# A change to a kernel

A Trainium2 kernel in Tile. Each change is traced through the code before it is run; then its result is given, and at the end why.

## The inputs

From the reference program:

~~~python
D_MODEL = 1024
BATCH = 1
SEQ = 128
DEPTH = 1
DEC_BATCH = 1
DEC_SEQ = 512
PAST_LEN = 128
GRID_W = 64
MLA_HEADS = 8
QK_NOPE = 128
QK_ROPE = 64
V_HEAD = 128
Q_LORA = 256
KV_LORA = 256
ROPE_BASE = 10000.0
ATTN_BLOCK = 128
SSD_HEADS = 16
SSD_HEADDIM = 64
SSD_INNER = SSD_HEADS * SSD_HEADDIM
SSD_GROUPS = 4
SSD_STATE = 64
SSD_CONV = 3
SSD_CHUNK = 128
SSD_CONV_DIM = SSD_INNER + 2 * SSD_GROUPS * SSD_STATE
D_FF = 2816
FFN_CONV = 3
EPS = 1e-6
IN_SPLITS = (Q_LORA, KV_LORA, QK_ROPE, SSD_INNER, SSD_INNER, SSD_GROUPS * SSD_STATE,
             SSD_GROUPS * SSD_STATE, 2 * SSD_HEADS, D_MODEL, D_MODEL)
IN_COLS = Q_LORA + KV_LORA + QK_ROPE + 2 * SSD_INNER + 2 * SSD_GROUPS * SSD_STATE + 2 * SSD_HEADS + 2 * D_MODEL
kernel_name = "hybrid_mla_ssd_convffn_diffusion_step"
~~~

The reference program's inputs, by name, type and shape:

~~~text
x_prompt: float32 [1, 128, 1024]
x_sample: float32 [1, 512, 1024]
c: float32 [1, 1024]
cache_ckv: float32 [1, 1, 128, 256]
cache_krope: float32 [1, 1, 128, 64]
state_ssd: float32 [1, 1, 2, 16, 64, 64]
c_ctx: float32 [1024]
w_ada: float32 [1, 1024, 6144]
b_ada: float32 [1, 6144]
norm_attn_g: float32 [1, 1024]
w_in: float32 [1, 1024, 5216]
q_norm_g: float32 [1, 256]
kv_norm_g: float32 [1, 256]
w_uq: float32 [1, 256, 1536]
w_ukv: float32 [1, 256, 2048]
w_o_mla: float32 [1, 1024, 1024]
ssd_conv_w: float32 [1, 3, 1536]
ssd_conv_b: float32 [1, 1536]
ssd_dt_bias: float32 [1, 2, 16]
ssd_A_log: float32 [1, 2, 16]
ssd_D: float32 [1, 16]
ssd_norm_g: float32 [1, 1024]
w_o_ssd: float32 [1, 1024, 1024]
w_out: float32 [1, 1024, 1024]
norm_ffn_g: float32 [1, 1024]
w_up: float32 [1, 1024, 5632]
ffn_conv_w: float32 [1, 3, 5632]
ffn_conv_b: float32 [1, 5632]
w_down: float32 [1, 2816, 1024]
final_norm_g: float32 [1024]
~~~

## The kernel

This version passes the check below.

~~~python
import math
from contextlib import ExitStack
import numpy as np
import concourse.bass as bass
import concourse.tile as tile
from concourse import mybir
from concourse._compat import with_exitstack
F32 = mybir.dt.float32
F32R = mybir.dt.float32r
AF = mybir.ActivationFunctionType
ALU = mybir.AluOpType
AX = mybir.AxisListType
D = 1024
NP = 128
NS = 512
T = NP + NS
CTX = 128
KD = D // 128
H = 8
HP = H // 2
SH = 16
NG = 4
NC = T // 128
DFF = 2816
NF = DFF // 128
HALF = 384
GRID_W = 64
EPS = 1e-6
RAW = 4
WARM = 40
WARM2 = 8
ROWS = 8
NR1 = 4
SCALE = 1.0 / math.sqrt(192)
L0 = 512 - HALF
V_GATT, V_GFFN, V_GFIN, V_BADA = 0, 8, 16, 24
V_GQ, V_GKV, V_GSSD, V_DSSD = 72, 74, 76, 84
V_CW, V_CB = 92, 128
V_FW, V_FB = 140, 272
V_DTB, V_ALOG, V_EPS, V_END = 316, 348, 380, 381
@with_exitstack
def trunk_kernel(ctx: ExitStack, tc: tile.TileContext, a: dict):
    nc = tc.nc
    PE, ACT, DVE, POOL = nc.tensor, nc.scalar, nc.vector, nc.gpsimd
    cp = ctx.enter_context(tc.tile_pool(name="cp", bufs=1))
    ws = ctx.enter_context(tc.tile_pool(name="ws", bufs=2))
    pg = ctx.enter_context(tc.tile_pool(name="pg", bufs=21))
    pp = ctx.enter_context(tc.tile_pool(name="pp", bufs=2, space=bass.MemoryType.PSUM))
    uid = [0]
    def nm(s):
        uid[0] += 1
        return f"{s}{uid[0]}"
    def page(dt=F32, pool=None):
        return (pool or pg).tile([128, T], dt, tag="pgr", name=nm("pg"))
    def stage():
        return pg.tile([128, T], F32, tag="stg", name=nm("st"), bufs=2)
    def big():
        return pp.tile([128, 1024], F32, tag="big", name=nm("big"), bufs=2)
    def small():
        return pp.tile([128, 512], F32, tag="sm", name=nm("sm"), bufs=4)
    def f(x):
        return x.bitcast(F32)
    def sub(eng, out, x, hi):
        eng.tensor_tensor(out, x, f(hi), ALU.subtract)
    def split(hi, lo, src, eng=None):
        ACT.copy(hi, src)
        sub(eng or DVE, lo, src, hi)
    wn = [0]
    def wpair(pool=None, bufs=2):
        p = pool or ws
        return (
            p.tile([128, 1024], F32R, tag="whi", name=nm("whi"), bufs=bufs),
            p.tile([128, 1024], F32R, tag="wlo", name=nm("wlo"), bufs=bufs),
        )
    def wload(src, n, eng=None, pair=None):
        raw = ws.tile([128, 1024], F32, tag="raw", name=nm("raw"), bufs=RAW)
        nc.sync.dma_start(raw[:, :n], src)
        hi, lo = pair or wpair()
        split(hi[:, :n], lo[:, :n], raw[:, :n], eng or POOL)
        return hi, lo
    def mm3(outs, hi, lo, rhs, first, last):
        plan = [(hi, rhs[0]), (hi, rhs[1]), (lo, rhs[0])]
        for i, (w, r) in enumerate(plan):
            for o, s in outs:
                PE.matmul(o, w, r[:, s], start=first and i == 0, stop=last and i == 2)
    def halves(ps):
        return [(ps[:, L0:512], slice(0, HALF)), (ps[:, 512 : 512 + T - HALF], slice(HALF, T))]
    def mid(ps):
        return ps[:, L0 : L0 + T]
    GROUPS = ((0, slice(0, NP)), (1, slice(NP, T)))
    cv = cp.tile([128, KD, 2], F32)
    nc.scalar.dma_start(cv, a["cvec"])
    vec = cp.tile([128, V_END], F32)
    cons = cp.tile([128, 6 * 128], F32)
    ident, ones, le, ge, gt, lt = (cons[:, i * 128 : (i + 1) * 128] for i in range(6))
    gtr = cp.tile([128, 128], F32R)
    ltr = cp.tile([128, 128], F32R)
    eps = vec[:, V_EPS : V_EPS + 1]
    mod = cp.tile([128, 48, 2], F32)
    a1 = cp.tile([128, 8, 2], F32)
    a2 = cp.tile([128, 8, 2], F32)
    def sumsq(sqs, c):
        ps = small()
        for i in range((c.stop - c.start) // 128):
            o = c.start + i * 128
            for n, sq in enumerate(sqs):
                PE.matmul(ps[:, i : i + 1], sq[:, o : o + 128], ones[:, 0:1], start=n == 0, stop=n == len(sqs) - 1)
        return ps
    def rstd_cols(ps, n, nt):
        st = ws.tile([128, 8], F32, tag="rst", name=nm("rst"), bufs=2)[:, 0:nt]
        ACT.activation(st, ps[:, 0:nt], AF.Sqrt, bias=eps, scale=1.0 / n)
        DVE.reciprocal(st, st)
        return st
    def diag(dg, st):
        for i in range(st.shape[1]):
            DVE.tensor_scalar(dg[:, i * 128 : (i + 1) * 128], ident, st[:, i : i + 1], None, ALU.mult)
    def rstd_rows(ps, n, c):
        w = c.stop - c.start
        dg = ws.tile([128, HALF], F32, tag="dg", name=nm("dg"), bufs=1)[:, 0:w]
        diag(dg, rstd_cols(ps, n, w // 128))
        rp = small()[:, 0:w]
        PE.matmul(rp, ones, dg, start=True, stop=True)
        return rp
    dummy = cp.tile([128, 1], F32)
    def sqrt_table(x):
        ACT.activation(dummy, x[:, 0:1], AF.Sqrt)
    PARTS = (slice(0, HALF), slice(HALF, T))
    def rstd_full(sq, n, out, dg):
        st = rstd_cols(sumsq([sq], slice(0, T)), n, NC)
        diag(dg, st)
        for c in PARTS:
            rp = small()[:, 0 : c.stop - c.start]
            PE.matmul(rp, ones, dg[:, c], start=True, stop=True)
            ACT.copy(out[:, c], rp)
    def add_sq(acc, x, sq):
        ACT.activation(sq, x, AF.Square)
        if acc is not None:
            POOL.tensor_tensor(sq, sq, acc, ALU.add)
        return sq
    def ada_mm(js, raws=None):
        n = len(js)
        ps = small()
        for i, j in enumerate(js):
            raw = raws[i] if raws else ws.tile([128, 1024], F32, tag="raw", name=nm("raw"), bufs=RAW)
            nc.sync.dma_start(raw, a["w_ada"][j])
            for s in range(2):
                for g in range(4):
                    k = 2 * g + s
                    PE.matmul(
                        ps[32 * g : 32 * g + 32, i * 128 : (i + 1) * 128],
                        cs[:, k, :],
                        raw[:, k * 128 : (k + 1) * 128],
                        start=s == 0,
                        stop=s == 1,
                        tile_position=(0, 32 * g),
                    )
        sb = raw[:, 0 : n * 128]
        ACT.copy(sb, ps[:, 0 : n * 128])
        return ps, sb
    def ada_sum(js, ps, sb):
        n = len(js)
        pt = ps[:, 256 : 256 + n * 128]
        for i in range(n):
            c = slice(i * 128, (i + 1) * 128)
            PE.transpose(pt[:, c], sb[:, c], ident)
        st = ws.tile([128, 2, 2], F32, tag="adast", name=nm("adast"), bufs=2)
        DVE.tensor_reduce(st[:, 0:n, :], pt.rearrange("p (i g r) -> p i r g", g=4, r=32)[:, :, 0:2, :], AX.X, ALU.add)
        for i, j in enumerate(js):
            DVE.tensor_scalar(mod[:, j, :], st[:, i, :], vec[:, V_BADA + j : V_BADA + j + 1], None, ALU.add)
    def ada_rows(tiles, tile, nraw):
        crow = []
        for r in range(2):
            t = tile("crow", 2)
            nc.sync.dma_start(t, a["crow"][r : r + 1, :].to_broadcast([128, D]))
            ACT.activation(t, t, AF.Silu)
            crow.append(t)
        left = list(tiles)
        def step(after):
            j = left.pop(0)
            raw = tile("araw", nraw)
            nc.sync.dma_start(raw, a["w_adar"][j - 16])
            with tc.issue_after(after.ins):
                for r in range(2):
                    out = raw if r else tile("junk", 1)
                    DVE.scalar_tensor_tensor(out, raw, 1.0, crow[r], ALU.mult, ALU.mult, accum_out=mod[:, j, r : r + 1])
                DVE.tensor_scalar(mod[:, j, :], mod[:, j, :], vec[:, V_BADA + j : V_BADA + j + 1], None, ALU.add)
        return step
    def scale_col(out, sc, g):
        DVE.tensor_scalar(out, sc, 1.0, vec[:, g : g + 1], ALU.add, ALU.mult)
    def modulate(xn, acol, sh, hi, lo, eng):
        for r, s in GROUPS:
            DVE.tensor_scalar(xn[:, s], xn[:, s], acol[:, r : r + 1], sh[:, r : r + 1], ALU.mult, ALU.add)
        ACT.copy(hi, xn)
        sub(eng, lo, xn, hi)
    xn = []
    sqp = ctx.enter_context(ExitStack())
    tmp = sqp.enter_context(tc.tile_pool(name="tmp", bufs=3))
    warm = tmp.tile([128, 512], F32R, name="warm", bufs=1)
    wps = small()
    def warm_up(n):
        for _ in range(n):
            PE.matmul(wps, warm[:, 0:128], warm, start=True, stop=True)
    def ada_h(k):
        js = (8 + k, k)
        parts[k] = (js, *ada_mm(js, [tmp.tile([128, 1024], F32, tag="araw", name=nm("araw"), bufs=8) for _ in range(2)]))
    def ada_col(k):
        if k < ROWS:
            ada_sum(*parts.pop(k))
        scale_col(a1[:, k, :], mod[:, 8 + k, :], V_GATT + k)
    def make_h(k):
        (POOL if k in (3, 5) else DVE).tensor_tensor(xn[k], xn[k], r, ALU.mult)
        hi, lo = page(F32R), page(F32R)
        modulate(xn[k], a1[:, k, :], mod[:, k, :], hi, lo, POOL if k in (1, 3, 5) else DVE)
        hT.append((hi, lo))
    def first_raw(src, n):
        raw = ws.tile([128, 1024], F32, tag="raw", name=nm("raw"), bufs=RAW)[:, 0:n]
        nc.sync.dma_start(raw, src)
        return [t[:, 0:n] for t in wpair(tmp, 3)] + [raw]
    def first_split(w):
        split(w[0], w[1], w[2], POOL)
    parts = {}
    hT = []
    kv = [page(), page()]
    krdt = cp.tile([128, T], F32)
    cs = cp.tile([128, KD, 32], F32)
    r = tmp.tile([128, T], F32, tag="r", name="r0", bufs=2)
    dg = tmp.tile([128, T], F32, tag="r", name="dg0", bufs=2)
    with tc.manual_schedule(engines={PE.engine, ACT.engine, DVE.engine, nc.sync.engine}):
        DVE.memset(f(warm), 0.0)
        DVE.memset(cs, 0.0)
        ACT.activation(cs[:, :, 0:2], cv, AF.Silu)
        sqrt_table(cs[:, 0, 2:])
        warm_up(WARM)
        for k in range(KD):
            t = page()
            nc.sync.dma_start(t, a["xT"][k])
            xn.append(t)
        nc.sync.dma_start(vec, a["vecs"])
        nc.sync.dma_start(cons, a["consts"])
        sqs = []
        for k in range(KD):
            sq = tmp.tile([128, T], F32, tag="sq", name=nm("sq"), bufs=5)
            ACT.activation(sq, xn[k], AF.Square)
            sqs.append(sq)
            if k == 3:
                POOL.tensor_tensor(sq, sq, sqs[2], ALU.add)
            elif k != 2 and k:
                DVE.tensor_tensor(sqs[0], sqs[0], sq, ALU.add)
            if k == 6:
                DVE.tensor_tensor(sqs[0], sqs[0], sqs[3], ALU.add)
        st = rstd_cols(sumsq([sqs[0]], slice(0, T)), D, NC)
        diag(dg, st)
        ada_h(0)
        first = [first_raw(a["w_ckv"][0], 1024)]
        first_split(first[0])
        first.append(first_raw(a["w_ckv"][1], 1024))
        first.append(first_raw(a["w_krdt"], 768))
        for c in PARTS:
            rp = small()[:, 0 : c.stop - c.start]
            PE.matmul(rp, ones, dg[:, c], start=True, stop=True)
            ACT.copy(r[:, c], rp)
        first_split(first[1])
        ada_col(0)
        make_h(0)
        first_split(first[2])
        outs3 = [halves(big()), halves(big()), [(small()[:, 0:HALF], slice(0, HALF)), (small()[:, 0 : T - HALF], slice(HALF, T))]]
        ada_h(1)
        warm_up(WARM2)
        ada_col(1)
        make_h(1)
        for k in range(KD):
            if k + 2 < ROWS:
                ada_h(k + 2)
            for (hi, lo, _), outs in zip(first, outs3):
                m = hi.shape[1] // KD
                s = slice(k * m, (k + 1) * m)
                mm3([(o[:m], c) for o, c in outs], hi[:, s], lo[:, s], hT[k], k == 0, k == KD - 1)
            if k + 2 < KD:
                ada_col(k + 2)
                make_h(k + 2)
    for dst, outs in zip(kv + [krdt[:96]], outs3):
        for o, c in outs:
            ACT.copy(dst[:, c], o[: dst.shape[0]])
    ACT.copy(gtr, gt)
    ACT.copy(ltr, lt)
    sqp.close()
    def proj(src, n=128, m=128):
        hi, lo = wload(src, KD * m)
        ps = big()
        for k in range(KD):
            s = slice(k * m, (k + 1) * m)
            outs = [(o[:m], c) for o, c in halves(ps)]
            mm3(outs, hi[:, s], lo[:, s], hT[k], k == 0, k == KD - 1)
        return ps
    scr = {}
    def spill(name, m, st):
        d = tc.dram_tile([128, T], F32, name=f"scr_{name}{m}")
        nc.sync.dma_start(d, st)
        scr[name, m] = d
    def gate_tile(name, m):
        ps = proj(a["w_" + name][m])
        st = stage()
        ACT.copy(st, mid(ps))
        spill(name, m, st)
    def conv(dst, p, w, b):
        ACT.activation(dst, p, AF.Identity, bias=vec[:, b : b + 1], scale=vec[:, w + 1 : w + 2])
        for lo_, hi_ in ((0, NP), (NP, T)):
            DVE.scalar_tensor_tensor(
                dst[:, lo_ + 1 : hi_], p[:, lo_ : hi_ - 1], vec[:, w : w + 1], dst[:, lo_ + 1 : hi_], ALU.mult, ALU.add
            )
            DVE.scalar_tensor_tensor(
                dst[:, lo_ : hi_ - 1], p[:, lo_ + 1 : hi_], vec[:, w + 2 : w + 3], dst[:, lo_ : hi_ - 1], ALU.mult, ALU.add
            )
    def xbc_tile(m):
        ps = proj(a["w_xbc"][m])
        t = stage()
        conv(t, mid(ps), V_CW + 3 * m, V_CB + m)
        spill("xbc", m, t)
    tiles = [lambda m=m: xbc_tile(m) for m in range(12)]
    tiles += [lambda m=m: gate_tile("gm", m) for m in range(8)]
    per_head = [[] for _ in range(H)]
    for n, fn in enumerate(tiles):
        per_head[n * H // len(tiles)].append(fn)
    att = ExitStack()
    ost = ExitStack()
    op = ost.enter_context(tc.tile_pool(name="op", bufs=8, side="right"))
    awk = ExitStack()
    ap = awk.enter_context(tc.tile_pool(name="ap", bufs=1))
    cos = ap.tile([128, NS], F32)
    nc.scalar.dma_start(cos, a["rope"][0])
    sin = ap.tile([128, NS], F32)
    nc.scalar.dma_start(sin, a["rope"][1])
    swap = [(i + 16) % 32 for i in range(32)]
    def rope(x, pool, n=128):
        sw = pool.tile([128, NS], F32, tag="sw", name=nm("sw"))
        xs = x[:n, NP:T]
        DVE.stream_shuffle(sw[:n], xs, swap)
        POOL.tensor_tensor(sw[:n], sw[:n], sin[:n], ALU.mult)
        DVE.tensor_tensor(xs, xs, cos[:n], ALU.mult)
        DVE.tensor_tensor(xs, xs, sw[:n], ALU.add)
    def normed(srcs, gcol, n):
        sqs = []
        for i, t in enumerate(srcs):
            sq = ap.tile([128, T], F32, tag="sq", name=nm("sq"), bufs=2)
            ACT.activation(sq, t, AF.Square)
            sqs.append(sq)
        for c in PARTS:
            rp = rstd_rows(sumsq(sqs, c), n, c)
            for i, t in enumerate(srcs):
                DVE.scalar_tensor_tensor(t[:, c], t[:, c], vec[:, gcol + i : gcol + i + 1], rp, ALU.mult, ALU.mult)
    cq = []
    for i in range(2):
        ps = proj(a["w_cq"][i])
        t = page()
        ACT.copy(t, mid(ps))
        cq.append(t)
    normed(kv, V_GKV, 256)
    KT = T + CTX
    ckv = []
    for i in range(2):
        nc.scalar.dma_start(a["out_ckv"][i], kv[i][:, 0:NP])
        hi = ap.tile([128, KT], F32R, name=nm("ckvh"))
        lo = ap.tile([128, KT], F32R, name=nm("ckvl"))
        split(hi[:, 0:T], lo[:, 0:T], kv[i])
        c = ap.tile([128, CTX], F32, tag="cctx", name=nm("cctx"))
        nc.scalar.dma_start(c, a["cckvT"][i])
        split(hi[:, T:KT], lo[:, T:KT], c)
        ckv.append((hi, lo))
    normed(cq, V_GQ, 256)
    cqs = []
    for i in range(2):
        hi = ap.tile([128, T], F32R, name=nm("cqh"))
        lo = ap.tile([128, T], F32R, name=nm("cql"))
        split(hi, lo, cq[i])
        cqs.append((hi, lo))
    nc.scalar.dma_start(a["out_kr"], krdt[0:64, 0:NP])
    kr = page()
    DVE.tensor_copy(kr[0:64], krdt[0:64])
    rope(kr, ap, 64)
    nc.scalar.dma_start(kr[64:128], kr[0:64])
    krc = ap.tile([128, CTX], F32, tag="cctx", name="krc")
    nc.scalar.dma_start(krc, a["ckrT"])
    krs = (ap.tile([128, KT], F32R, name="krh"), ap.tile([128, KT], F32R, name="krl"))
    split(krs[0][:, 0:T], krs[1][:, 0:T], kr)
    split(krs[0][:, T:KT], krs[1][:, T:KT], krc)
    oT = []
    def attend(q, qr, k, v, hh, qs, ks, out, ntile):
        nk = (ks.stop - ks.start) // 128
        probs = []
        rr = slice(64 * hh, 64 * hh + 64)
        for t in range(ntile):
            qc = slice(qs + 128 * t, qs + 128 * t + 128)
            w = min(nk * 128, 320)
            parts = []
            for n0 in range(0, nk * 128, w):
                ps = small()
                parts.append((ps[:, 0:w], slice(ks.start + n0, ks.start + n0 + w)))
            mm3(parts, q[0][:, qc], q[1][:, qc], k, True, False)
            for w_, k_, rows in ((qr, krs[0], slice(0, 128)), (qr, krs[1], rr)):
                for sv, sl in parts:
                    PE.matmul(sv, w_[rows, qc], k_[rows, sl], start=False, stop=k_ is krs[1])
            st = ap.tile([128, 8], F32, tag="st", name=nm("st"), bufs=6)
            n = len(parts)
            for i, (sv, _) in enumerate(parts):
                DVE.reduce_max(st[:, i : i + 1], sv, AX.X)
            DVE.tensor_scalar(st[:, 2:3], st[:, 0:1], st[:, n - 1 : n], -SCALE, ALU.max, ALU.mult)
            p = ap.tile([128, 640], F32, tag="p", name=nm("p"), bufs=4)
            pv = p[:, 0 : nk * 128]
            for i, (sv, _) in enumerate(parts):
                ACT.activation(
                    p[:, i * w : (i + 1) * w], sv, AF.Exp, bias=st[:, 2:3], scale=SCALE, accum_out=st[:, 4 + i : 5 + i]
                )
            if n == 2:
                DVE.tensor_tensor(st[:, 4:5], st[:, 4:5], st[:, 5:6], ALU.add)
            DVE.reciprocal(st[:, 3:4], st[:, 4:5])
            DVE.tensor_scalar(pv, pv, st[:, 3:4], None, ALU.mult)
            probs.append(p)
        n = 128 * ntile
        po = small()
        for kt in range(nk):
            pt = small()
            for t in range(ntile):
                PE.transpose(pt[:, t * 128 : (t + 1) * 128], probs[t][:, kt * 128 : (kt + 1) * 128], ident)
            ph = ap.tile([128, 512], F32R, tag="pth", name=nm("pth"), bufs=2)
            pl = ap.tile([128, 512], F32R, tag="ptl", name=nm("ptl"), bufs=2)
            split(ph[:, :n], pl[:, :n], pt[:, :n])
            vt = ks.start // 128 + kt
            vc = slice(128 * hh, 128 * hh + 128)
            mm3([(po[:, :n], slice(0, n))], v[0][:, vt, vc], v[1][:, vt, vc], (ph, pl), kt == 0, kt == nk - 1)
        ACT.copy(out, po[:, :n])
    def lowrank(wh, wl, off, src, n, evac):
        w = n // 2
        parts = [(small()[:, 0:w], slice(j * w, j * w + w)) for j in range(2)]
        for i in range(2):
            s = slice(off + 128 * i, off + 128 * i + 128)
            mm3(parts, wh[:, s], wl[:, s], src[i], i == 0, i == 1)
        for p, c in parts:
            evac(p, c)
    for fn in per_head[0]:
        fn()
    per_head[0] = []
    for hp in range(HP):
        uh, ul = wload(a["w_rv"][hp], 768, DVE)
        qrt = ap.tile([128, T], F32, tag="sq", name=nm("qrt"), bufs=2)
        lowrank(uh, ul, 0, cqs, T, lambda p, c: ACT.copy(qrt[:, c], p))
        rope(qrt, ap)
        qrd = ap.tile([128, T], F32, tag="sq", name=nm("qrd"), bufs=2)
        nc.sync.dma_start(qrd[64:128], qrt[0:64])
        nc.sync.dma_start(qrd[0:64], qrt[64:128])
        qrs = []
        for hh in range(2):
            qr = ap.tile([128, T], F32R, tag=f"qr{hh}", name=nm("qr"))
            own, dup = slice(64 * hh, 64 * hh + 64), slice(64 - 64 * hh, 128 - 64 * hh)
            ACT.copy(qr[own], qrt[own])
            ACT.copy(qr[dup], qrd[dup])
            sub(POOL, qr[dup], qrd[dup], qr[dup])
            qrs.append(qr)
        v = (
            ap.tile([128, 6, 256], F32R, tag="vh", name=nm("vh")),
            ap.tile([128, 6, 256], F32R, tag="vl", name=nm("vl")),
        )
        for t2 in range(3):
            ps = small()
            for j in range(2):
                tc_ = slice((2 * t2 + j) * 128, (2 * t2 + j + 1) * 128)
                for i in range(2):
                    s = slice(256 + 256 * i, 512 + 256 * i)
                    mm3([(ps[:, j * 256 : (j + 1) * 256], s)], ckv[i][0][:, tc_], ckv[i][1][:, tc_], (uh, ul), i == 0, i == 1)
            pv = ps.rearrange("p (j n) -> p j n", j=2)
            split(v[0][:, 2 * t2 : 2 * t2 + 2, :], v[1][:, 2 * t2 : 2 * t2 + 2, :], pv)
        for hh in range(2):
            h = 2 * hp + hh
            uh, ul = wload(a["w_qk"][h], 512, DVE)
            q = (ap.tile([128, T], F32R, tag="qh", name=nm("qh")), ap.tile([128, T], F32R, tag="ql", name=nm("ql")))
            lowrank(uh, ul, 0, cqs, T, lambda p, c: split(q[0][:, c], q[1][:, c], p))
            k = (ap.tile([128, KT], F32R, tag="kh", name=nm("kh")), ap.tile([128, KT], F32R, tag="kl", name=nm("kl")))
            lowrank(uh, ul, 256, ckv, KT, lambda p, c: split(k[0][:, c], k[1][:, c], p))
            o = page(F32, op)
            oT.append(o)
            attend(q, qrs[hh], k, v, hh, 0, slice(0, NP), o[:, 0:NP], 1)
            attend(q, qrs[hh], k, v, hh, NP, slice(NP, KT), o[:, NP:T], 4)
            for fn in per_head[h]:
                fn()
    awk.close()
    swk = ExitStack()
    sd = swk.enter_context(tc.tile_pool(name="sd", bufs=1))
    op2 = att.enter_context(tc.tile_pool(name="op2", bufs=16))
    for h in range(H):
        o = (page(F32R, op2), page(F32R, op2))
        split(o[0], o[1], oT[h])
        oT[h] = o
    ost.close()
    xst = ExitStack()
    xp = xst.enter_context(tc.tile_pool(name="xp", bufs=8, side="right"))
    ps = small()
    for c in range(NC):
        PE.transpose(ps[:, c * 96 : (c + 1) * 96], krdt[:96, c * 128 : (c + 1) * 128], ident[:96, :96])
    dtr = ps[:, 0 : NC * 96].rearrange("p (c n) -> p c n", c=NC)[:, :, 64:96]
    S3 = [128, NC, 32]
    dt = sd.tile(S3, F32)
    e1 = sd.tile(S3, F32)
    e2 = sd.tile(S3, F32)
    e3 = sd.tile(S3, F32)
    DVE.tensor_tensor(dt, dtr, vec[:, V_DTB : V_DTB + 32].unsqueeze(1).to_broadcast(S3), ALU.add)
    ACT.activation(e1, dt, AF.Abs)
    ACT.activation(e1, e1, AF.Exp, scale=-1.0)
    DVE.tensor_scalar(e2, e1, 2.0, None, ALU.add)
    DVE.reciprocal(e2, e2)
    DVE.tensor_tensor(e1, e1, e2, ALU.mult)
    DVE.tensor_tensor(e2, e1, e1, ALU.mult)
    DVE.tensor_scalar(e3, e2, 1.0 / 17, None, ALU.mult)
    for n in (15, 13, 11, 9, 7, 5, 3):
        DVE.scalar_tensor_tensor(e3, e3, 1.0 / n, e2, ALU.add, ALU.mult)
    DVE.scalar_tensor_tensor(e3, e3, 1.0, e1, ALU.add, ALU.mult)
    DVE.tensor_scalar(dt, dt, 0.0, None, ALU.max)
    DVE.scalar_tensor_tensor(dt, e3, 2.0, dt, ALU.mult, ALU.add)
    ea = sd.tile([128, 32], F32)
    ACT.activation(ea, vec[:, V_ALOG : V_ALOG + 32], AF.Exp)
    dA = sd.tile(S3, F32)
    DVE.scalar_tensor_tensor(dA, dt, -1.0, ea.unsqueeze(1).to_broadcast(S3), ALU.mult, ALU.mult)
    dAh = sd.tile(S3, F32R)
    dAl = sd.tile(S3, F32R)
    split(dAh, dAl, dA)
    ps = small()
    PE.matmul(ps[:, 0:80], le, dA[:, :, 0:16], start=True, stop=True)
    PE.matmul(ps[:, 80:160], ge, dA[:, :, 16:32], start=True, stop=True)
    PE.matmul(ps[:, 160:320], ones, dA.rearrange("p c n -> p (c n)"), start=True, stop=True)
    ac = sd.tile(S3, F32)
    for d in range(2):
        DVE.tensor_copy(ac[:, :, 16 * d : 16 * d + 16], ps[:, 80 * d : 80 * d + 80].rearrange("p (c n) -> p c n", c=NC))
    tot = ps[:, 160:320].rearrange("p (c n) -> p c n", c=NC)
    cdec = sd.tile(S3, F32)
    ACT.activation(cdec, tot, AF.Exp)
    wd = sd.tile(S3, F32)
    DVE.tensor_tensor(wd, tot, ac, ALU.subtract)
    ACT.activation(wd, wd, AF.Exp)
    DVE.tensor_tensor(wd, wd, dt, ALU.mult)
    ACT.activation(ac, ac, AF.Exp)
    eh = sd.tile([128, NC, 64], F32R)
    split(eh[:, :, 0:32], eh[:, :, 32:64], ac)
    ps = small()
    for c in range(4):
        PE.transpose(ps[:64, c * 128 : (c + 1) * 128], f(eh)[:, c + 1, :], ident)
    eT = sd.tile([64, NS], F32R)
    ACT.copy(eT, ps[:64, :])
    self_ = sd.tile([64, SH * 128], F32R, name="sel")
    for q4 in range(4):
        st = page()[:64, 0:512]
        nc.scalar.dma_start(st, a["sel"][:, q4 * 512 : (q4 + 1) * 512])
        DVE.tensor_copy(self_[:, q4 * 512 : (q4 + 1) * 512], st)
    mg = []
    ar = att.enter_context(tc.tile_pool(name="ar", bufs=1))
    ada_next = ada_rows((*range(16, 24), *range(40, 48)), lambda tag, bufs: ar.tile([128, D], F32, tag=tag, name=nm(tag), bufs=bufs), NR1)
    for m in range(8):
        g = page()
        nc.sync.dma_start(g, scr["gm", m])
        ACT.activation(g, g, AF.Sigmoid)
        hi, lo = wload(a["w_o_mla"][m], 1024)
        ps = big()
        for k in range(8):
            s = slice(k * 128, (k + 1) * 128)
            mm3(halves(ps), hi[:, s], lo[:, s], oT[k], k == 0, k == 7)
        t = page()
        ev = DVE.tensor_tensor(t, mid(ps), g, ALU.mult)
        d = tc.dram_tile([128, T], F32, name=f"scr_mg{m}")
        nc.sync.dma_start(d, t)
        mg.append(d)
        for _ in range(2):
            ada_next(ev)
    att.close()
    ssd = ExitStack()
    sp = swk.enter_context(tc.tile_pool(name="sp", bufs=1))
    def k2(dt=F32):
        return sp.tile([128, 512], dt, tag="k2", name=nm("k2"), bufs=9)
    xb = []
    for m in range(12):
        t = page(F32, xp) if m < 8 else sp.tile([128, T], F32, tag="bc", name=nm("bc"), bufs=4)
        nc.sync.dma_start(t, scr["xbc", m])
        ACT.activation(t, t, AF.Silu)
        xb.append(t)
    xtok = [sp.tile([128, D], F32, name=f"xtok{c}") for c in range(NC)]
    btok = [sp.tile([128, 256], F32, name=f"btok{c}") for c in range(NC)]
    for c in range(NC):
        cc = slice(c * 128, (c + 1) * 128)
        ps = small()
        for j in range(2):
            PE.transpose(ps[:, j * 128 : (j + 1) * 128], xb[8 + j][:, cc], ident)
        ACT.copy(btok[c], ps[:, 0:256])
        for m4 in range(2):
            ps = small()
            for j in range(4):
                PE.transpose(ps[:, j * 128 : (j + 1) * 128], xb[4 * m4 + j][:, cc], ident)
            ACT.copy(xtok[c][:, 512 * m4 : 512 * m4 + 512], ps)
    hf = [sp.tile([128, D], F32, name=f"hf{c}") for c in range(4)]
    nc.scalar.dma_start(hf[0][0:64], a["h0T"][0:64])
    nc.scalar.dma_start(hf[3][64:128], a["h0T"][64:128])
    for c in range(NC):
        for g in range(NG):
            if g % 2 == 0:
                ps = small()
            xw = k2().rearrange("p (d n) -> p d n", d=2)
            for d, eng in enumerate((DVE, POOL)):
                w = wd[:, c, 16 * d + 4 * g : 16 * d + 4 * g + 4].unsqueeze(2).to_broadcast([128, 4, 64])
                eng.tensor_tensor(
                    xw[:, d, :].rearrange("p (h n) -> p h n", h=4),
                    xtok[c][:, 256 * g : 256 * g + 256].rearrange("p (h n) -> p h n", h=4),
                    w,
                    ALU.mult,
                )
            for d in range(2):
                PE.matmul(
                    ps[64 * d : 64 * d + 64, 256 * (g % 2) : 256 * (g % 2) + 256],
                    btok[c][:, 64 * g : 64 * g + 64],
                    xw[:, d, :],
                    start=True,
                    stop=True,
                    tile_position=(0, 64 * d),
                )
            if g % 2 == 0:
                continue
            qc = slice(512 * (g // 2), 512 * (g // 2) + 512)
            if c == 0:
                st = k2()
                ACT.copy(st, ps)
                nc.sync.dma_start(a["out_ssd"][:, qc], st)
            if 0 < c < 4:
                ACT.copy(hf[c][0:64, qc], ps[0:64])
            if c > 1:
                ACT.copy(hf[c - 2][64:128, qc], ps[64:128])
    for s in range(3):
        for d, (i, o) in ((0, (s, s + 1)), (1, (3 - s, 2 - s))):
            rows = slice(64 * d, 64 * d + 64)
            for q2 in range(2):
                t = k2()
                hs = slice(8 * q2, 8 * q2 + 8)
                cs_ = slice(512 * q2, 512 * q2 + 512)
                dec = cdec[rows, i + 1, 16 * d : 16 * d + 16][:, hs].unsqueeze(2).to_broadcast([64, 8, 64])
                DVE.tensor_tensor(
                    t[rows].rearrange("p (h n) -> p h n", h=8),
                    hf[i][rows, cs_].rearrange("p (h n) -> p h n", h=8),
                    dec,
                    ALU.mult,
                )
                DVE.tensor_tensor(hf[o][rows, cs_], hf[o][rows, cs_], t[rows], ALU.add)
    for g in range(NG):
        rows = slice(64 * (g % 2), 64 * (g % 2) + 64)
        bT, cT = xb[8 + g // 2], xb[10 + g // 2]
        cd = page()
        for d in range(2):
            nc.sync.dma_start(cd[64 * d : 64 * d + 64, NP:T], cT[rows, NP:T])
        sl, su = page(), page()
        for c0, c1 in ((0, 1), (1, NC)):
            ps = small()
            for c in range(c0, c1):
                cc = slice(c * 128, (c + 1) * 128)
                PE.matmul(ps[:, (c - c0) * 128 : (c - c0 + 1) * 128], bT[rows, cc], cT[rows, cc], start=True, stop=True)
            n = c1 - c0
            for o, msk in ((sl, le), (su, ge)):
                DVE.tensor_tensor(
                    o[:, c0 * 128 : c1 * 128].rearrange("p (c n) -> p c n", c=n),
                    ps[:, 0 : n * 128].rearrange("p (c n) -> p c n", c=n),
                    msk.unsqueeze(1).to_broadcast([128, n, 128]),
                    ALU.mult,
                )
        W = []
        for c in range(NC):
            B4 = [128, 4, 128]
            def v4(t):
                return t.rearrange("p (h n) -> p h n", h=4)
            def hb(t, d):
                return t[:, c, 16 * d + 4 * g : 16 * d + 4 * g + 4].unsqueeze(2).to_broadcast(B4)
            def rb(t):
                return t.unsqueeze(1).to_broadcast(B4)
            zp = small()
            for i, (d, src, msk, lh) in enumerate(((0, dAh, le, gtr), (0, dAl, le, gtr), (1, dAh, ge, ltr), (1, dAl, ge, ltr))):
                t = k2(F32R)
                if i % 2:
                    for h in range(4):
                        col = 16 * d + 4 * g + h
                        ACT.activation(t[:, h * 128 : (h + 1) * 128], msk, AF.Copy, scale=f(src)[:, c, col : col + 1])
                else:
                    DVE.tensor_tensor(v4(t), rb(msk), hb(f(src), d), ALU.mult)
                PE.matmul(zp, lh, t, start=i == 0, stop=i == 3)
            e = k2()
            ACT.activation(e, zp, AF.Exp)
            w1, w2 = k2(), k2()
            cc = slice(c * 128, (c + 1) * 128)
            DVE.tensor_tensor(v4(w1), rb(sl[:, cc]), hb(dt, 0), ALU.mult)
            POOL.tensor_tensor(v4(w2), rb(su[:, cc]), hb(dt, 1), ALU.mult)
            POOL.tensor_tensor(w1, w1, w2, ALU.add)
            DVE.tensor_tensor(w1, w1, e, ALU.mult)
            W.append(w1)
        for pr in range(2):
            m = 2 * g + pr
            cse = []
            for hh in range(2):
                h = 2 * m + hh
                bp = small()
                PE.matmul(bp, self_[:, h * 128 : (h + 1) * 128], eT, start=True, stop=True)
                t = k2()
                DVE.tensor_tensor(t, bp, cd[:, NP:T], ALU.mult)
                cse.append(t)
            ps0, ps1 = small(), small()
            for c in range(NC):
                ps = ps1 if c else ps0
                oc = slice(max(c - 1, 0) * 128, max(c, 1) * 128)
                for hh in range(2):
                    h = 2 * m + hh
                    hr = slice(64 * hh, 64 * hh + 64)
                    hl = 2 * pr + hh
                    PE.matmul(
                        ps[hr, oc], xtok[c][:, h * 64 : h * 64 + 64], W[c][:, hl * 128 : hl * 128 + 128],
                        start=True, stop=c == 0, tile_position=(0, 64 * hh),
                    )
                if c:
                    for hh in range(2):
                        h = 2 * m + hh
                        hr = slice(64 * hh, 64 * hh + 64)
                        PE.matmul(
                            ps[hr, oc], hf[c - 1][:, h * 64 : h * 64 + 64], cse[hh][:, (c - 1) * 128 : c * 128],
                            start=False, stop=True, tile_position=(0, 64 * hh),
                        )
            dcol = vec[:, V_DSSD + m : V_DSSD + m + 1]
            for pv, cc in ((ps0[:, 0:NP], slice(0, NP)), (ps1, slice(NP, T))):
                DVE.scalar_tensor_tensor(xb[m][:, cc], xb[m][:, cc], dcol, pv, ALU.mult, ALU.add)
    for m in range(8):
        gate_tile("z", m)
    for m in range(8):
        gate_tile("gs", m)
    swk.close()
    yp = ssd.enter_context(tc.tile_pool(name="yp", bufs=16))
    ys = []
    acc = None
    for m in range(8):
        zt = page()
        nc.sync.dma_start(zt, scr["z", m])
        ACT.activation(zt, zt, AF.Silu)
        y = xb[m]
        DVE.tensor_tensor(y, y, zt, ALU.mult)
        acc = add_sq(acc, y, zt)
        hi, lo = page(F32R, yp), page(F32R, yp)
        gc = vec[:, V_GSSD + m : V_GSSD + m + 1]
        ACT.activation(hi, y, AF.Identity, scale=gc)
        DVE.scalar_tensor_tensor(lo, y, gc, f(hi), ALU.mult, ALU.subtract)
        ys.append((hi, lo))
    rs = page()
    rstd_full(acc, D, rs, page())
    xst.close()
    mst = ExitStack()
    mp = mst.enter_context(tc.tile_pool(name="mp", bufs=16, side="right"))
    mer = []
    sxs = ExitStack()
    sx = sxs.enter_context(tc.tile_pool(name="sx", bufs=1, side="right"))
    ada_next = ada_rows(range(24, 40), lambda tag, bufs: sx.tile([128, D], F32, tag=tag, name=nm(tag), bufs=bufs), 2)
    for m in range(8):
        g = page()
        nc.sync.dma_start(g, scr["gs", m])
        ACT.activation(g, g, AF.Sigmoid)
        POOL.tensor_tensor(g, g, rs, ALU.mult)
        t = page()
        nc.sync.dma_start(t, mg[m])
        whi, wlo = wload(a["w_o_ssd"][m], 1024)
        ps = big()
        for k in range(8):
            s = slice(k * 128, (k + 1) * 128)
            mm3(halves(ps), whi[:, s], wlo[:, s], ys[k], k == 0, k == 7)
        DVE.tensor_tensor(g, mid(ps), g, ALU.mult)
        ev = DVE.tensor_tensor(t, t, g, ALU.add)
        hi, lo = page(F32R, mp), page(F32R, mp)
        split(hi, lo, t)
        mer.append((hi, lo))
        ada_next(ev)
    def residual(dst, ps, gcol, src, cols):
        for r, g in GROUPS:
            lo_, hi_ = max(g.start, cols.start), min(g.stop, cols.stop)
            if lo_ < hi_:
                ins = DVE.scalar_tensor_tensor(
                    dst[:, lo_:hi_], ps[:, lo_ - cols.start : hi_ - cols.start], mod[:, gcol, r : r + 1], src[:, lo_:hi_], ALU.mult, ALU.add
                )
        return ins
    KEEP = 3
    def norm_part(acc, sq, c):
        return rstd_rows(sumsq([acc, sq], c), D, c)
    ssd.close()
    hold = ExitStack()
    hp_ = hold.enter_context(tc.tile_pool(name="hold", bufs=1))
    x1, x1d = [], []
    todo = []
    def out_part(m, w, x, sq, c, ps=None):
        ps = (small() if ps is None else ps)[:, 0 : c.stop - c.start]
        for k in range(8):
            s = slice(k * 128, (k + 1) * 128)
            mm3([(ps, c)], w[0][:, s], w[1][:, s], mer[k], k == 0, k == 7)
        ev = residual(x, ps, 16 + m, x, c)
        ACT.activation(sq[:, c], x[:, c], AF.Square)
        return ev
    acc = page()
    for m in range(8):
        x = hp_.tile([128, T], F32, tag="x1", name=nm("x1"), bufs=8)
        nc.sync.dma_start(x, a["xT"][m])
        keep = m >= 8 - KEEP
        w = wload(a["w_out"][m], 1024, pair=wpair(hp_, KEEP) if keep else None)
        sq = acc if m == 0 else page()
        ev = out_part(m, w, x, sq, PARTS[0])
        if keep:
            todo.append((m, w, x, sq))
        else:
            out_part(m, w, x, sq, PARTS[1])
        if m == 2:
            sqrt_table(sq)
        if 0 < m < 7:
            cc = PARTS[0] if keep else slice(0, T)
            POOL.tensor_tensor(acc[:, cc], acc[:, cc], sq[:, cc], ALU.add)
        ada_next(ev)
        scale_col(a2[:, m, :], mod[:, 32 + m, :], V_GFFN + m)
        x1.append(x)
        x1d.append(tc.dram_tile([128, T], F32, name=f"scr_x{m}"))
    h2 = [(page(F32R), page(F32R)) for _ in range(KD)]
    def h2_part(c):
        rp = norm_part(acc, todo[-1][3], c)
        for k in range(KD):
            nc.sync.dma_start(x1d[k][:, c], x1[k][:, c])
            DVE.tensor_tensor(x1[k][:, c], x1[k][:, c], rp, ALU.mult)
            for r, g in GROUPS:
                lo_, hi_ = max(g.start, c.start), min(g.stop, c.stop)
                if lo_ < hi_:
                    xs = x1[k][:, lo_:hi_]
                    DVE.tensor_scalar(xs, xs, a2[:, k, r : r + 1], mod[:, 24 + k, r : r + 1], ALU.mult, ALU.add)
            hi, lo = h2[k]
            ACT.copy(hi[:, c], x1[k][:, c])
            sub(POOL if k % 2 else DVE, lo[:, c], x1[k][:, c], hi[:, c])
    ahead = [big(), big(), small()]
    h2_part(PARTS[0])
    for (m, w, x, sq), ps in zip(todo, ahead):
        out_part(m, w, x, sq, PARTS[1], ps)
        if m < 7:
            POOL.tensor_tensor(acc[:, PARTS[1]], acc[:, PARTS[1]], sq[:, PARTS[1]], ALU.add)
    w = wload(a["w_up"][2], 1024, pair=wpair(hp_, KEEP))
    early = page()
    def early_part(c):
        ps = small()[:, 0 : c.stop - c.start]
        for k in range(8):
            s = slice(k * 128, (k + 1) * 128)
            mm3([(ps, c)], w[0][:, s], w[1][:, s], h2[k], k == 0, k == 7)
        ACT.copy(early[:, c], ps)
    early_part(PARTS[0])
    h2_part(PARTS[1])
    early_part(PARTS[1])
    hold.close()
    sxs.close()
    mst.close()
    fl = ctx.enter_context(tc.tile_pool(name="fl", bufs=28))
    fr = ctx.enter_context(tc.tile_pool(name="fr", bufs=14, side="right"))
    act = []
    for i in range(NF):
        us = []
        for j in range(2):
            if i == 1 and j == 0:
                p = early
            else:
                whi, wlo = wload(a["w_up"][2 * i + j], 1024)
                ps = big()
                p = mid(ps)
                for outs in [[o] for o in halves(ps)] if i == 0 else [halves(ps)]:
                    for k in range(8):
                        s = slice(k * 128, (k + 1) * 128)
                        mm3(outs, whi[:, s], wlo[:, s], h2[k], k == 0, k == 7)
            u = stage() if j else page()
            conv(u, p, V_FW + 3 * (2 * i + j), V_FB + 2 * i + j)
            us.append(u)
        ACT.activation(us[0], us[0], AF.Silu)
        DVE.tensor_tensor(us[0], us[0], us[1], ALU.mult)
        fp = fl if i < 14 else fr if i < 21 else pg
        hi, lo = page(F32R, fp), page(F32R, fp)
        split(hi, lo, us[0])
        act.append((hi, lo))
    x2 = []
    acc = page()
    for m in range(8):
        x = page()
        nc.sync.dma_start(x, x1d[m])
        last = m == 7
        wts = []
        step = 5 if last else 8
        for k0 in range(0, NF, step):
            n = min(step, NF - k0)
            pair = (page(F32R), page(F32R)) if last else None
            wts += [(k0, n, wload(a["w_down"][m][:, k0 * 128 : (k0 + n) * 128], n * 128, pair=pair))]
            if not last:
                if k0 == 0:
                    ps = big()
                outs = halves(ps)
                hi, lo = wts[-1][2]
                for k in range(n):
                    s = slice(k * 128, (k + 1) * 128)
                    mm3(outs, hi[:, s], lo[:, s], act[k0 + k], k0 + k == 0, k0 + k == NF - 1)
        sq = acc if m == 0 else stage()
        if not last:
            residual(x, mid(ps), 40 + m, x, slice(0, T))
            ACT.activation(sq, x, AF.Square)
            if m == 5:
                sqrt_table(sq)
            if m:
                POOL.tensor_tensor(acc, acc, sq, ALU.add)
        x2.append(x)
    x = x2[7]
    for c, ps in zip(PARTS, (small(), big())):
        ps = ps[:, 0 : c.stop - c.start]
        for k0, n, (hi, lo) in wts:
            for k in range(n):
                s = slice(k * 128, (k + 1) * 128)
                mm3([(ps, c)], hi[:, s], lo[:, s], act[k0 + k], k0 + k == 0, k0 + k == NF - 1)
        residual(x, ps, 47, x, c)
        ACT.activation(sq[:, c], x[:, c], AF.Square)
        rp = norm_part(acc, sq, c)
        for m in range(8):
            g = vec[:, V_GFIN + m : V_GFIN + m + 1]
            DVE.scalar_tensor_tensor(x2[m][:, c], x2[m][:, c], g, rp, ALU.mult, ALU.mult)
            nc.sync.dma_start(a["out_y"][m][:, c], x2[m][:, c])
def _consts():
    k = np.arange(128)[:, None]
    i = np.arange(128)[None, :]
    cons = [k == i, np.ones((128, 128), bool), k <= i, k >= i, k > i, k < i]
    cons = np.concatenate([c.astype(np.float32) for c in cons], axis=1)
    r = np.arange(64)[:, None, None]
    h = np.arange(SH)[None, :, None]
    p = np.arange(128)[None, None, :]
    sel = ((r % 32) == h + 16 * (p >= 64)).astype(np.float32).reshape(64, SH * 128)
    n = 16
    t = np.arange(NS)
    inv = np.float32(10000.0) ** (-np.arange(n, dtype=np.float32) / np.float32(n))
    ang = np.stack([(t // GRID_W).astype(np.float32)[None, :] * inv[:, None], (t % GRID_W).astype(np.float32)[None, :] * inv[:, None]])
    ang = np.broadcast_to(ang[None, :, None], (2, 2, 2, n, NS))
    sign = np.array([-1.0, 1.0], np.float32)[None, None, :, None, None]
    cos = np.cos(ang).astype(np.float32).reshape(128, NS)
    sin = (np.sin(ang) * sign).astype(np.float32).reshape(128, NS)
    return cons, sel, np.stack([cos, sin])
def _layout(i):
    f32 = np.float32
    def cols(w, idx=None):
        kk, m = w.shape
        return np.ascontiguousarray(w.reshape(kk // 128, 128, m // 128, 128).transpose(2, 1, 0, 3)).reshape(m // 128, 128, kk)
    def vcol(v):
        return np.asarray(v).reshape(-1, 128).T
    w_in = np.asarray(i["w_in"])[0]
    o = np.cumsum([0, 256, 256, 64, 1024, 1024, 256, 256, 32, 1024, 1024])
    part = [w_in[:, o[j] : o[j + 1]] for j in range(10)]
    cq, ckv, kr, z, xs, bm, cm, dt, gm, gs = part
    krdt = np.concatenate([kr, dt], axis=1)
    d = {}
    d["w_krdt"] = np.ascontiguousarray(krdt.reshape(8, 128, 96).transpose(1, 0, 2)).reshape(128, 768)
    d["w_cq"], d["w_ckv"], d["w_z"], d["w_gm"], d["w_gs"] = (cols(t) for t in (cq, ckv, z, gm, gs))
    d["w_xbc"] = cols(np.concatenate([xs, bm, cm], axis=1))
    w_ada = np.asarray(i["w_ada"])[0]
    d["w_ada"] = cols(np.ascontiguousarray(w_ada[:, : 2 * D]))
    d["w_adar"] = np.ascontiguousarray(w_ada[:, 2 * D :].T).reshape(32, 128, D)
    d["crow"] = np.ascontiguousarray(np.concatenate([np.asarray(i["c_ctx"]).reshape(1, D), np.asarray(i["c"])], axis=0))
    for n in ("w_o_mla", "w_o_ssd", "w_out", "w_down"):
        d[n] = cols(np.asarray(i[n])[0])
    up = np.asarray(i["w_up"])[0].reshape(D, 2, NF, 128).transpose(0, 2, 1, 3).reshape(D, 2 * DFF)
    d["w_up"] = cols(up)
    uq = np.asarray(i["w_uq"])[0].reshape(2, 128, H, 192)
    ukv = np.asarray(i["w_ukv"])[0].reshape(2, 128, H, 256)
    def kt(w, n):
        return w.transpose(2, 1, 0, 3).reshape(-1, 128, 2 * n)
    d["w_qk"] = np.ascontiguousarray(np.concatenate([kt(uq[..., :128], 128), kt(ukv[..., :128], 128)], axis=-1))
    rope_w = kt(np.ascontiguousarray(uq[..., 128:]).reshape(2, 128, HP, 128), 128)
    v_w = kt(np.ascontiguousarray(ukv[..., 128:]).reshape(2, 128, HP, 256), 256)
    d["w_rv"] = np.ascontiguousarray(np.concatenate([rope_w, v_w], axis=-1))
    x = np.concatenate([np.asarray(i["x_prompt"])[0], np.asarray(i["x_sample"])[0]], axis=0)
    d["xT"] = np.ascontiguousarray(x.T).reshape(8, 128, T)
    d["cvec"] = np.ascontiguousarray(
        np.stack([np.asarray(i["c_ctx"]), np.asarray(i["c"])[0]], axis=-1).reshape(8, 128, 2).transpose(1, 0, 2)
    )
    d["cckvT"] = np.ascontiguousarray(np.asarray(i["cache_ckv"])[0, 0].T).reshape(2, 128, CTX)
    ck = np.asarray(i["cache_krope"])[0, 0].T
    d["ckrT"] = np.ascontiguousarray(np.concatenate([ck, ck], axis=0))
    d["h0T"] = np.ascontiguousarray(np.asarray(i["state_ssd"])[0, 0].transpose(0, 3, 1, 2)).reshape(128, D)
    def rep(v):
        return np.broadcast_to(np.asarray(v).reshape(1, 32), (128, 32))
    def taps(w, perm=lambda t: t):
        return np.stack([vcol(perm(w[j])) for j in range(3)], axis=-1).reshape(128, -1)
    def il(v):
        return v.reshape(2, NF, 128).transpose(1, 0, 2).reshape(-1)
    vecs = [
        vcol(i["norm_attn_g"]), vcol(i["norm_ffn_g"]), vcol(i["final_norm_g"]), vcol(i["b_ada"]),
        vcol(i["q_norm_g"]), vcol(i["kv_norm_g"]), vcol(i["ssd_norm_g"]),
        vcol(np.repeat(np.asarray(i["ssd_D"])[0], 64)),
        taps(np.asarray(i["ssd_conv_w"])[0]), vcol(i["ssd_conv_b"]),
        taps(np.asarray(i["ffn_conv_w"])[0], il), vcol(il(np.asarray(i["ffn_conv_b"])[0])),
        rep(i["ssd_dt_bias"]), rep(i["ssd_A_log"]), np.full((128, 1), EPS, f32),
    ]
    d["vecs"] = np.ascontiguousarray(np.concatenate(vecs, axis=1))
    d["consts"], d["sel"], d["rope"] = _consts()
    return d
_OUTS = {
    "out_y": (8, 128, T),
    "out_ckv": (2, 128, NP),
    "out_kr": (64, NP),
    "out_ssd": (128, D),
}
def kernel(**inputs):
    import concourse.bacc as _bacc
    import concourse.tile as _tile
    from concourse.bass_utils import run_bass_kernel_spmd as _run
    arrays = _layout(inputs)
    nc = _bacc.Bacc("TRN2", target_bir_lowering=False, num_devices=1)
    aps = {n: nc.dram_tensor(n, v.shape, F32, kind="ExternalInput").ap() for n, v in arrays.items()}
    for n, s in _OUTS.items():
        aps[n] = nc.dram_tensor(n, s, F32, kind="ExternalOutput").ap()
    with _tile.TileContext(nc) as tc:
        trunk_kernel(tc, aps)
    res = _run(nc, [arrays], core_ids=[0]).results[0]
    y = np.ascontiguousarray(np.asarray(res["out_y"]).reshape(D, T).T)
    ckv = np.ascontiguousarray(np.asarray(res["out_ckv"]).reshape(256, NP).T)
    kr = np.ascontiguousarray(np.asarray(res["out_kr"]).T)
    st = np.asarray(res["out_ssd"]).reshape(2, 64, SH, 64).transpose(0, 2, 3, 1)
    return (
        np.ascontiguousarray(y[:NP])[None],
        np.ascontiguousarray(y[NP:])[None],
        ckv[None, None],
        kr[None, None],
        np.ascontiguousarray(st)[None, None],
    )
~~~

## The check

Each version is built for the chip and then run in the instruction-level simulator with its race detector on. The run must end, and the outputs must be finite and agree with the reference within bounds. A version can fail by a data race, a semaphore race, a deadlock, NaN or inf, wrong values, a read of memory that it has not written, or a refusal by the build. The simulator fills memory that was never written with NaN and refuses most reads of bytes that still belong to an earlier tile. Tile gives a tile its slot at its first write; tiles of one tag take their slots in the order in which the code first writes them, while other ready work may be reordered; a deadlock over slots is found when the kernel is built. The race detector takes semaphore waits and drains, with what follows from them, as order. Queue order serves between TensorE's matmuls and transposes, except in the row-tile case below; on another engine it does not order a compute instruction's write after an earlier compute instruction's read, whatever the distance. It also counts as data races, when nothing orders them, two engines on one PSUM bank and 32-partition quadrant, reads included; two matmuls from different row tiles of one tiling mode into one bank and quadrant; and two Pool instructions in which different Q7 cores both read or both write the same 16 partitions, the cores being counted from each operand's start partition. A wait on an engine's compute instruction covers its earlier compute instructions. Most reads of SBUF or PSUM bytes last written under another tensor's name are refused, padding included.

## Change 1, to the kernel above

~~~diff
--- before.py
+++ after.py
@@ -29,7 +29,6 @@
 RAW = 4
 WARM = 40
 WARM2 = 8
-ROWS = 8
 NR1 = 4
 SCALE = 1.0 / math.sqrt(192)
 L0 = 512 - HALF
@@ -204,11 +203,11 @@
         js = (8 + k, k)
         parts[k] = (js, *ada_mm(js, [tmp.tile([128, 1024], F32, tag="araw", name=nm("araw"), bufs=8) for _ in range(2)]))
     def ada_col(k):
-        if k < ROWS:
-            ada_sum(*parts.pop(k))
+        ada_sum(*parts.pop(k))
         scale_col(a1[:, k, :], mod[:, 8 + k, :], V_GATT + k)
+    def norm_x(k):
+        (POOL if k in (3, 5) else DVE).tensor_tensor(xn[k], xn[k], r, ALU.mult)
     def make_h(k):
-        (POOL if k in (3, 5) else DVE).tensor_tensor(xn[k], xn[k], r, ALU.mult)
         hi, lo = page(F32R), page(F32R)
         modulate(xn[k], a1[:, k, :], mod[:, k, :], hi, lo, POOL if k in (1, 3, 5) else DVE)
         hT.append((hi, lo))
@@ -228,6 +227,7 @@
     with tc.manual_schedule(engines={PE.engine, ACT.engine, DVE.engine, nc.sync.engine}):
         DVE.memset(f(warm), 0.0)
         DVE.memset(cs, 0.0)
+        ACT.activation(dummy, cs[:, 0, 2:3], AF.Silu)
         ACT.activation(cs[:, :, 0:2], cv, AF.Silu)
         sqrt_table(cs[:, 0, 2:])
         warm_up(WARM)
@@ -255,27 +255,39 @@
         first_split(first[0])
         first.append(first_raw(a["w_ckv"][1], 1024))
         first.append(first_raw(a["w_krdt"], 768))
+        ada_col(0)
         for c in PARTS:
             rp = small()[:, 0 : c.stop - c.start]
             PE.matmul(rp, ones, dg[:, c], start=True, stop=True)
             ACT.copy(r[:, c], rp)
         first_split(first[1])
-        ada_col(0)
+        norm_x(0)
         make_h(0)
+        outs3 = [halves(big()), halves(big()), [(small()[:, 0:HALF], slice(0, HALF)), (small()[:, 0 : T - HALF], slice(HALF, T))]]
+        warm_up(WARM2)
+        ada_h(1)
         first_split(first[2])
-        outs3 = [halves(big()), halves(big()), [(small()[:, 0:HALF], slice(0, HALF)), (small()[:, 0 : T - HALF], slice(HALF, T))]]
-        ada_h(1)
-        warm_up(WARM2)
+        norm_x(1)
         ada_col(1)
         make_h(1)
-        for k in range(KD):
-            if k + 2 < ROWS:
-                ada_h(k + 2)
+        def first_mm(k):
             for (hi, lo, _), outs in zip(first, outs3):
                 m = hi.shape[1] // KD
                 s = slice(k * m, (k + 1) * m)
                 mm3([(o[:m], c) for o, c in outs], hi[:, s], lo[:, s], hT[k], k == 0, k == KD - 1)
+        first_mm(0)
+        ada_h(2)
+        ada_h(3)
+        for k in range(1, KD):
+            if k > 1 and k + 2 < KD:
+                ada_h(k + 2)
+            if k == 1:
+                norm_x(2)
+                ada_col(2)
+                make_h(2)
+            first_mm(k)
             if k + 2 < KD:
+                norm_x(k + 2)
                 ada_col(k + 2)
                 make_h(k + 2)
     for dst, outs in zip(kv + [krdt[:96]], outs3):
@@ -470,7 +482,7 @@
             split(v[0][:, 2 * t2 : 2 * t2 + 2, :], v[1][:, 2 * t2 : 2 * t2 + 2, :], pv)
         for hh in range(2):
             h = 2 * hp + hh
-            uh, ul = wload(a["w_qk"][h], 512, DVE)
+            uh, ul = wload(a["w_qk"][h], 512, DVE, pair=(page(F32R), page(F32R)) if h == 0 else None)
             q = (ap.tile([128, T], F32R, tag="qh", name=nm("qh")), ap.tile([128, T], F32R, tag="ql", name=nm("ql")))
             lowrank(uh, ul, 0, cqs, T, lambda p, c: split(q[0][:, c], q[1][:, c], p))
             k = (ap.tile([128, KT], F32R, tag="kh", name=nm("kh")), ap.tile([128, KT], F32R, tag="kl", name=nm("kl")))
~~~

### Trace

1. The hunks, in order.
- `ROWS = 8` is removed.
- `ada_col` loses its guard. `norm_x` is split out of `make_h`.
- A Silu activation into `dummy` is added, reading `cs[:, 0, 2:3]`.
- `ada_col(0)` moves ahead of the `rp` matmuls (tag "sm"). `make_h(0)` moves ahead of `outs3`. `warm_up(WARM2)` precedes `ada_h(1)`, and `first_split(first[2])` follows it.
- The loop body becomes `first_mm`. `first_mm(0)` is peeled, then `ada_h(2)` and `ada_h(3)` run back to back (tags "sm", "araw").
- `wload` for head 0 takes two tag "pgr" pages instead of the `ws` pair.

2. Is `ROWS` still used? Its two uses were `if k < ROWS` and `if k + 2 < ROWS`, and both are gone. The remaining `rows` names are lower-case locals. With ROWS = KD = 8 the guard was always true, so dropping it changes nothing in `ada_col`.

3. The new activation. `cs` has shape [128, 8, 32], so `cs[:, 0, 2:3]` is [128, 1], matching `dummy`. Its bytes come from `DVE.memset(cs, 0.0)`, written just before under the same name. Silu of 0 is finite.
Its neighbour on ACT writes `cs[:, :, 0:2]`, which is disjoint from column 2. The later `sqrt_table` writes `dummy` again, a same-engine write after write which Tile tracks, and no line reads `dummy`. The operand sits in SBUF, and Silu is already used on this engine.

4. Does `ada_col(0)` at its new place find its inputs? `ada_sum` reads `sb` (copied by ACT inside `ada_h(0)`), `ident` from `cons`, and `vec` at `V_BADA`. Both DMAs, `nc.sync.dma_start(vec, ...)` and the one for `cons`, are earlier in the code. `parts[0]` was set by `ada_h(0)`. `scale_col` writes `a1[:, 0, :]`, and `modulate` reads it only later, in `make_h(0)`. The data dependencies are satisfied in program order.

5. Indices of the rewritten loop, run by hand.
- Before it: `ada_h` 0, `ada_col` 0, `norm_x` 0, `make_h` 0, `ada_h` 1, `norm_x` 1, `ada_col` 1, `make_h` 1. So `hT` has two entries.
- Then `first_mm(0)` with start true, `ada_h(2)`, `ada_h(3)`.
- k=1: `norm_x(2)`, `ada_col(2)`, `make_h(2)`, then `first_mm(1)` reads `hT[1]`, then 3 is normalised and modulated. `k > 1` is false, so `ada_h(3)` is not repeated.
- k=2: `ada_h(4)`, `first_mm(2)`, then index 4.
- k=5: `ada_h(7)`, `first_mm(5)`, then index 7.
- k=6 and 7: `first_mm` only, the last with stop true.

Each key 0..7 is inserted once and popped once. `hT` is appended in order 0..7, and each xn[k] is multiplied by `r` exactly once before `modulate`. The accumulation sums the same eight terms.

6. Can the four "sm" slots run out under the manual order? First writes come as wps, sumsq ps, A0, rp0, rp1, A1, O0, O1, A2, A3, A4 and so on.
- At rp0, wps, sumsq and A0 hold at most three. A0 and sumsq are also already finished in program order, by the tensor_reduce and the Sqrt activation.
- rp1 takes another free slot. `ACT.copy(r[:, c], rp)` releases the rps.
- The last use of wps is `warm_up(WARM2)`, now before A1. A1 ends at `ada_col(1)`.
- O0 and O1 are first written in `first_mm(0)`. A2 and A3 bring the count to O0, O1, A2, A3 = 4, exactly full.
- A4 at k=2 needs A2, released by `ada_col(2)` at k=1, before A4. A5 needs A3, released after `first_mm(1)`.

Every release precedes the demand in program order, and the manual engines keep that order, so no cycle forms. The two `big` tiles are outs3's alone until evacuation.

7. The "araw" ring has 8 bufs, two per `ada_h`. Indices 0 to 3 fill it. `ada_h(4)` reuses the slots of 0, whose last reader is the transpose in `ada_sum(0)`, far earlier. The "adast" tag has 2 bufs, and each `st` ends inside its own `ada_sum`.

8. PSUM conflicts and flags. `ada_h(2)` and `ada_h(3)` now stand between `first_mm(0)` and `first_mm(1)` while the outs3 groups are open. The Trainium skill's PSUM page says `first_mm` clears the bits of the 2 KiB bank written and only that bank; these tiles own other banks, so the open sums survive. Within an ada bank, the four column tiles (32g) write separate quadrants with two-step groups, untouched by the diff.

9. `norm_x(3)` and `norm_x(5)` run on POOL and the following `tensor_scalar` on DVE. The dependency is through xn[k], one tile name, so Tile places the wait. `r` is complete for both PARTS before `norm_x(0)`. All Pool operands here start at partition 0, so each Q7 core touches its own partitions.

10. `first_split(first[2])` after `ada_h(1)`: its raw DMA was issued by `first_raw` earlier. Its hi and lo are needed first in `first_mm(0)`, which comes later. ACT's copy of ada 1 ahead of it waits only for PE and DMA work already issued.

11. Pages of tag "pgr", 21 slots. When `make_h(k)` writes its two, live pages are (8-k) + 2k + 2 = 10 + k, at most 17. After it: hT 16, kv 2, cq 2, kr 1 = 21. Then the new pair of head 0 asks for two more. Could it wait for ever? kv is released by the `split` into ckv and the `out_ckv` DMA, cq by the split into cqs, kr by the split into krs and its copy `kr[64:128]`. All of these stand before the head loop, and none needs the pair. At most 16 + 2 need be held, and the pair ends with `lowrank(uh, ul, 256, ...)`.

12. Shape and dtype of that pair. Pages are [128, 640]; `wload` writes `[:, :512]`, and `lowrank` reads columns 0..255 then 256..511, all written. They are float32r, as matmul needs, written by ACT (hi) and DVE (lo). `h == 0` occurs once, and the other heads keep the `ws` pair. No pool grows.

13. Weighing. No fault was met. The riskiest new access is A3's claim on the fourth "sm" slot with O0, O1 and A2 live. It is closed by `warm_up(WARM2)` and `ada_col(1)` standing before, and by `ada_col(2)` before `ada_h(4)`. The page pair for head 0 comes second, closed by the splits of kv and cq. The forecast is that the version passes.

Verdict before the run: it passes the check (chance of passing: 92 in 100).

### Result

The version passed the check.

## Why change 1 passed

A near version read memory that it had not written, or went out of bounds:

~~~text
RuntimeError: Attempt to read data for sbuf tensor mod_73 (id: 11) accessed memory that's uninitialized
~~~

From that version to this one (the hunks that bear on the fault; 5 others are left out):

~~~diff
--- before.py
+++ after.py
@@ -30,8 +30,5 @@
 WARM = 40
 WARM2 = 8
-ROWS = 5
 NR1 = 4
-JCOLS = [j for j in range(16) if j % 8 < ROWS]
-JROWS = [j for j in range(48) if j not in JCOLS]
 SCALE = 1.0 / math.sqrt(192)
 L0 = 512 - HALF
@@ -207,6 +204,5 @@
         parts[k] = (js, *ada_mm(js, [tmp.tile([128, 1024], F32, tag="araw", name=nm("araw"), bufs=8) for _ in range(2)]))
     def ada_col(k):
-        if k < ROWS:
-            ada_sum(*parts.pop(k))
+        ada_sum(*parts.pop(k))
         scale_col(a1[:, k, :], mod[:, 8 + k, :], V_GATT + k)
     def norm_x(k):
@@ -283,10 +279,6 @@
         ada_h(2)
         ada_h(3)
-        left = []
-        if ROWS < KD:
-            row = ada_rows([8 + j for j in range(ROWS, KD)] + list(range(ROWS, KD)), lambda tag, bufs: tmp.tile([128, D], F32, tag="r" + tag, name=nm(tag), bufs=bufs), 2)
-            left = [row] * (2 * (KD - ROWS))
         for k in range(1, KD):
-            if k > 1 and k + 2 < ROWS:
+            if k > 1 and k + 2 < KD:
                 ada_h(k + 2)
             if k == 1:
@@ -299,6 +291,4 @@
                 ada_col(k + 2)
                 make_h(k + 2)
-                if left:
-                    left.pop(0)()
     for dst, outs in zip(kv + [krdt[:96]], outs3):
         for o, c in outs:
~~~

The change splits `make_h` and reorders the opening, so the riskiest point is whether both columns of `mod` exist when `make_h(k)` runs. They do: `js = (8 + k, k)` puts the scale and shift columns in one `ada_h`, and the unconditional `ada_sum(*parts.pop(k))` writes both before `scale_col` reads `mod[:, 8 + k, :]` and `modulate` reads `mod[:, k, :]`. Each k from 0 to 7 has its `ada_h` earlier in the code.

The near version set `ROWS=5`, so `ada_col` skipped `ada_sum` for k of 5 to 7. Columns then came from `left.pop(0)()`, placed after `make_h(k + 2)`, in the order 13, 14, 15, 5, 6, 7. Trips k = 1, 2, 3 wrote 13, 14 and 15, the third only after `make_h(5)`. `make_h(5)`, at k = 3, therefore read `mod[:, 5, :]`, which is written at k = 4. Only five trips satisfy `k + 2 < KD`, so the sixth step, column 7, never ran there.

The message names `mod_73` as uninitialized but not the column; column 5 is the likely first one. The deciding rule, write before read, is the message's and the check's. The passing kernel before the change kept `ROWS = 8`, so its guard was always true.

On a chip. No chip run of this version is shown, and a pass in the simulator leaves that open.

The trace in hindsight. The forecast was right. Steps 4 and 5 decided it: `ada_col(0)` finds its inputs, and each key 0..7 is "inserted once and popped once", so both `mod` columns precede `make_h(k)`. One slip, on which nothing rests: step 1 says that `make_h(0)` moves ahead of `outs3`, but it already stood there before the change; what moved past `outs3` is `first_split(first[2])`. Recounted: four `ada_h` calls of two tiles fill the 8 "araw" slots; O0, O1, A2 and A3 fill the 4 "sm" slots; pages peak at 21 of 21 before the head loop, then 16 + 2. The pass settles the slot doubts of steps 6, 7 and 11 for the build, and the sharing of banks in step 8 for the simulator.

To carry over. When a change reorders steps that fill columns of one shared tile, list for each loop trip which columns are written and which read, and count whether the trips cover every column before its reader.
